# A change to a kernel

A Trainium2 kernel in raw Bass. Each change is traced through the code before it is run; then its result is given, and at the end why.

## The inputs

From the reference program:

~~~python
D_MODEL = 1024
BATCH = 1
SEQ = 1024
DEPTH = 1
CHUNK = 64
Q_BLOCK = 128
GMLP_BLOCK = 128
A_GROUPS = 4
A_GDIM = 64
A_WIDTH = A_GROUPS * A_GDIM
B_HEADS = 4
B_QK_DIM = 64
B_V_DIM = 2 * B_QK_DIM
B_WIDTH = B_HEADS * B_V_DIM
C_HEADS = 4
C_HEAD_DIM = 64
C_WIDTH = C_HEADS * C_HEAD_DIM
IDX_HEADS = 8
IDX_DIM = 32
TOPK_MAX = 256
MIX_WIDTH = A_WIDTH + B_WIDTH + C_WIDTH
FFN_HIDDEN = -(-8 * D_MODEL // (3 * 256)) * 256
OFF_A_U = 0
OFF_A_V = OFF_A_U + A_WIDTH
OFF_B_Q = OFF_A_V + A_WIDTH
OFF_B_K = OFF_B_Q + B_HEADS * 2 * B_QK_DIM
OFF_B_V = OFF_B_K + B_HEADS * 2 * B_QK_DIM
OFF_C_Q = OFF_B_V + B_WIDTH
OFF_C_K = OFF_C_Q + C_WIDTH
OFF_C_V = OFF_C_K + C_WIDTH
OFF_I_Q = OFF_C_V + C_WIDTH
OFF_I_K = OFF_I_Q + IDX_HEADS * IDX_DIM
OFF_I_W = OFF_I_K + IDX_DIM
IN_WIDTH = OFF_I_W + IDX_HEADS
DEEPNORM_ALPHA = (2 * DEPTH) ** 0.25
DEEPNORM_BETA = (8 * DEPTH) ** -0.25
LN_EPS = 1e-5
A_HEADS = 8
A_HEAD_DIM = D_MODEL // 16
A_WIDTH_2 = A_HEADS * A_HEAD_DIM
def setup_inputs(seed=0):
    out = dict(first_inputs(seed))
    for name, value in second_inputs(seed + 1).items():
        if name != "x":
            out[name + "_2"] = value
    return out
def setup_inputs(seed=0):
    import zlib
    import numpy as np
    out = dict(_drawn_inputs(seed))
    spreads = {}
    factors = {'gmlp_b_s': 3.56,
     'gmlp_ln_g': 7.953,
     'gmlp_ln_b': 29.178,
     'lam_q1': 57.376,
     'lam_k2': 98.488,
     'diff_subln_g': 3.348,
     'ln2_b': 2.683,
     'g_mix_post_2': 3.891,
     'g_ff_pre_2': 3.719,
     'g_ff_post_2': 4.078,
     'b_f_2': 64.0,
     'pool_scale_2': 3.222,
     'lam_k1': 5.859}
    for name, (base, spread) in spreads.items():
        noise = np.random.default_rng([zlib.crc32(name.encode()), seed]).standard_normal(out[name].shape)
        drawn = base * np.exp(spread * noise) if base else spread * noise
        out[name] = jnp.asarray(drawn.astype(out[name].dtype))
    for name, factor in factors.items():
        out[name] = (out[name] * factor).astype(out[name].dtype)
    return out
~~~

## The kernel

This version passes the check below. Parts that the changes do not touch are left out, as marked.

~~~python
from contextlib import ExitStack
import concourse.bass as bass
from concourse import mybir
F32 = mybir.dt.float32
F32R = mybir.dt.float32r
I32 = mybir.dt.int32
BF16 = mybir.dt.bfloat16
ALU = mybir.AluOpType
ACT = mybir.ActivationFunctionType
AX = mybir.AxisListType
P = 128
S = 1024
D = 1024
NB = S // P
KT = D // P
FH = 2816
FT = FH // P
FF = 4096
FFT = FF // P
# ... lines 20 to 32 left out
RING, PARTS = 4, 3
HALF_PARTS = 2 * PARTS
SCORE_UNITS = [(b, h) for b in range(2, NB) for h in range(8)]
HALVES = (0, 1)
PLAIN1, PLAIN2 = 2, 4
SEVENS1, SEVENS2 = FT - 2 * PLAIN1, (FFT - 2 * PLAIN2) // 2
STORED1 = 16 + 16 * (PLAIN1 + SEVENS1 // 2)
def whole(n, dmas=1):
    return [(dmas, False)] * n
def split(n):
# ... lines 43 to 56 stand in the diff
    "cv": (whole(4, 2), [None, None, None, 3]),
# ... lines 58 to 79 left out
    "out2": (split(8), [None, None, None, 7]),
# ... lines 81 to 104 stand in the diff
        self.slot_before, self.part_before, self.halves = {}, {}, {}
        loads, uses, parts = [0] * RING, [0] * RING, [0] * PARTS
        pairs, fulls = [0] * 4, [0] * 4
        slot_free, half_free = [None] * RING, [None] * HALF_PARTS
        n_loads = n_parts = n_units = n_halves = 0
        for stage, i in ORDER:
            chunks, units = STAGES[stage] if stage != "idx" else IDX[i]
            self.pairs_at[stage, i] = list(pairs)
            for c, (dmas, kind) in enumerate(chunks):
                s, q = n_loads % RING, n_halves // 2 % PARTS
                loads[s] += 16 * dmas
                self.chunks[stage, i, c] = (s, loads[s], uses[s], q, parts[q], n_parts, kind)
                self.slot_before[stage, i, c] = slot_free[s]
# ... lines 118 to 123 stand in the diff
                if kind:
# ... lines 125 to 136 left out
            for u, chunk in enumerate(units):
                own = PAIRS_OF.get((stage, i))
                p = own[u % len(own)] if own else n_units % 4
                fulls[p] += chunk is None
# ... lines 141 to 146 stand in the diff
        return self.chunks[stage, i, c][1]
    def slot_uses(self, stage, i, c):
        return self.chunks[stage, i, c][2]
    def part(self, stage, i, c):
        return self.chunks[stage, i, c][3]
    def part_uses(self, stage, i, c):
        return self.chunks[stage, i, c][4]
    def half(self, stage, n):
        return self.halves[stage, n][0]
    def splits_before(self, stage, i, c):
        return self.chunks[stage, i, c][5]
    def pair(self, stage, i, u):
        return self.units[stage, i, u][0]
    def pair_uses(self, stage, i, u):
        return self.units[stage, i, u][1]
    def full(self, stage, i, u):
        p, _, chunk, fulls = self.units[stage, i, u]
        if chunk is None:
            return "psum_full", p, fulls
        s, _, uses, q, part_uses, _, is_split = self.chunks[stage, i, chunk]
        return ("parts_used", q, part_uses + 1) if is_split else ("weights_used", s, uses + 1)
def program(nc, t, out):
    L = Ledger()
    with ExitStack() as ctx:
        def sem(name):
            return ctx.enter_context(nc.semaphore(name))
        KB = 256
        END = 186 * KB
        arena = ctx.enter_context(nc.sbuf_tensor("arena", [P, END], F32))
# ... lines 176 to 186 left out
        def rounded(name, kb, *dims):
            return nc.alloc_sbuf_tensor_at(name, [P, *dims], F32R, offset=arena_base + kb * 1024)
# ... lines 189 to 225 left out
        w_high, w_low = w_parts[:, :, 0, :], w_parts[:, :, 1, :]
# ... lines 227 to 253 left out
        row_gain, row_gain2 = view(136, 2, 512), view(140, 2, 512)
        diag, diag2 = view(152, D), view(156, D)
        junk2 = view(152, D)
        y2_at, x2_at = view(32, KT, S), view(64, KT, S)
# ... lines 258 to 262 left out
        h2_first = alias("h2_first", 144, 2, 4, 512)
# ... lines 264 to 272 stand in the diff
        ident = small("ident", P, P)
# ... lines 274 to 277 left out
        at = [0]
# ... lines 279 to 293 left out
        rstd, nmr, ssq = cut(NB), cut(NB), cut(NB)
# ... lines 295 to 302 left out
        PS = ctx.enter_context(nc.psum_tensor("PS", [P, 8, 512], F32))
        def pair(p):
            return PS[:, 2 * p:2 * p + 2, :]
# ... lines 306 to 310 left out
        x3_dram = nc.dram_tensor("x3_spill", [S, D], F32).ap()
        hid1_dram = nc.dram_tensor("hid1_spill", [FT, P, S], F32).ap()
        hid2_dram = nc.dram_tensor("hid2_spill", [FFT, P, S], F32).ap()
        weights_loaded = [sem(f"weights_loaded{s}") for s in range(RING)]
# ... lines 315 to 317 left out
        psum_full = [sem(f"psum_full{p}") for p in range(4)]
        psum_free = [sem(f"psum_free{p}") for p in range(4)]
        dve_chain = sem("dve_chain")
        act_chain = sem("act_chain")
        pool_chain = sem("pool_chain")
        tile_moved = [sem(f"tile_moved{b}") for b in range(NB)]
        x_loaded, hid_stored, x1_stored = tile_moved, tile_moved[4:6], tile_moved[6:8]
# ... lines 325 to 349 left out
        x1_low_made, rows_back, y_moved = sem("x1_low_made"), sem("rows_back"), sem("y_moved")
        t_summed, t_high, t_made = sem("t_summed"), sem("t_high"), sem("t_made")
# ... lines 352 to 358 stand in the diff
# ... lines 359 to 372 left out
        x3_made, out_made, out_stored = sem("x3_made"), sem("out_made"), sem("out_stored")
        class Sevens:
            def __init__(self, stage, g0, t0, n, x_high, x_low, t_high, t_low, temps, sums):
                self.stage, self.n, self.sums = stage, n, sums
                self.first, self.shared, self.c00, self.c01, self.c10, self.c11 = temps
                b00, b10, b11 = ((slice(4 * r, 4 * r + 4), slice(512 * h, 512 * h + 512)) for r, h in ((0, 0), (1, 0), (1, 1)))
# ... lines 379 to 385 stand in the diff
                return [ring[:, L.slot(self.stage, g, c), 512 * h:512 * h + 512] for c in range(2) for h in range(2)]
            def raw(self, n):
                g, m = divmod(n, 7)
                a00, a01, _, a11 = self.quarters(g)
                s1, s2, s3, s4 = self.sums
                return (a00, s2, s1, s3, a01, s4, a11)[m]
            def part(self, n):
                q, e = divmod(L.half(self.stage, n), 2)
                return w_high[:, q, 512 * e:512 * e + 512], w_low[:, q, 512 * e:512 * e + 512]
            def bank(self, n):
                return (n + 6) % 8
            def product(self, g, m):
# ... lines 398 to 404 left out
            def pair_free(self, eng, p):
                for n in range(7 * self.n - 8, 7 * self.n):
                    if self.bank(n) // 2 == p:
                        self.bank_free(eng, n)
# ... lines 409 to 442 left out
            def pool(self, pool, g):
# ... lines 444 to 453 left out
                pool.tensor_tensor(s3, a00, a10, ALU.subtract).then_inc(self.summed, 1)
                pool.wait_ge(self.summed, sums + 2)
                pool.tensor_tensor(s4, a01, s2, ALU.subtract).then_inc(self.summed, 1)
                for n in range(7 * g, 7 * g + 7):
                    high, low = self.part(n)
                    pool.wait_ge(self.split_high, splits + n + 1)
# ... lines 460 to 470 stand in the diff
                dve.wait_ge(self.first_kept, self.g0 + g + 1)
# ... lines 472 to 478 left out
# ... lines 479 to 484 stand in the diff
            def __init__(self, stage, n0, sums, n_k, sevens, hidden, back, high, low):
                self.stage, self.sums, self.n_k, self.sevens, self.hidden = stage, sums, n_k, sevens, hidden
                self.back, self.high, self.low = back, high, low
                self.n0, self.split_high, self.split_low = n0, hid_high, hid_low
            def sp(self, sp, n, stored, value):
                h, k = divmod(n, self.n_k)
                self.sevens.after(sp, self.sevens.n - 1, 4)
                if n >= 4:
                    sp.wait_ge(self.split_low, self.n0 + n - 3)
                sp.wait_ge(stored, value)
                sp.dma_start(self.back[:, n % 4, :], self.hidden[k, :, half_of(h)]).then_inc(tile_moved[n % 4], 16)
            def act(self, act, n):
                act.wait_ge(tile_moved[n % 4], 16 * ((self.n0 + n) // 4 + 2))
                if n >= 4:
                    act.wait_ge(parts_used[L.part(self.stage, n - 4, 0)], L.part_uses(self.stage, n - 4, 0) + 1)
                act.copy(self.high[:, n % 4, :], self.back[:, n % 4, :]).then_inc(self.split_high, 1)
            def dve(self, dve, n):
                dve.wait_ge(self.split_high, self.n0 + n + 1)
                dve.tensor_tensor(self.low[:, n % 4, :], self.back[:, n % 4, :], self.high[:, n % 4, :].bitcast(F32),
                                  ALU.subtract).then_inc(self.split_low, 1)
            def pe(self, pe, h, between=None):
# ... lines 506 to 527 left out
                for u in range(4):
# ... lines 529 to 534 left out
                    else:
                        mm.then_inc(psum_full[L.pair(self.sums, h, u)], 1)
                    if between is not None and u:
                        between(u - 1)
            def sum_here(self, eng, h, u):
                if u < 3:
                    unit_here(eng, self.sums, h, u)
# ... lines 542 to 547 stand in the diff
                self.name, self.paired, self.units = name, paired, units
# ... lines 549 to 564 left out
            def slot(self, u, m):
                return 2 * (u % 3) + m
# ... lines 567 to 575 left out
            def pe(self, pe, before_last=None):
                def scores(u):
                    j, b = self.units[u]
                    N = P * (b + 1)
# ... lines 580 to 641 left out
            def act(self, act):
                def exps(u):
                    _, b = self.units[u]
                    N = P * (b + 1)
# ... lines 646 to 673 left out
            def dve(self, dve, link, beside=None):
# ... lines 675 to 689 left out
                def combine(u):
                    _, b = self.units[u]
                    N = P * (b + 1)
# ... lines 693 to 735 left out
        def tok(b):
            return slice(b * P, (b + 1) * P)
# ... lines 738 to 763 left out
            def after(act, u):
                if u % 3 == 1 and u // 3 < groups:
                    rows_out(act, first + u // 3)
# ... lines 767 to 804 left out
            prob2, probT2, (4, 5), pool_fill, None, f_decay)
# ... lines 806 to 820 stand in the diff
            pe.wait_ge(weights_used[L.slot(stage, i, c)], L.slot_uses(stage, i, c) + 1)
        def pair_here(pe, stage, i, u):
            if L.pair_uses(stage, i, u):
                pe.wait_ge(psum_free[L.pair(stage, i, u)], L.pair_uses(stage, i, u))
        def freed(eng, stage, i, u):
            eng.wait_ge(psum_free[L.pair(stage, i, u)], L.pair_uses(stage, i, u) + 1)
        def all_pairs_free(eng, stage, i=0):
# ... lines 828 to 830 left out
        def unit_here(eng, stage, i, u):
            kind, n, value = L.full(stage, i, u)
            eng.wait_ge({"weights_used": weights_used, "parts_used": parts_used, "psum_full": psum_full}[kind][n], value)
        def strip(of, b):
            return of[:, 2 * (b % 4):2 * (b % 4) + 2, 512 * (b // 4):512 * (b // 4) + 512]
        def half_of(h):
            return slice(512 * h, 512 * h + 512)
# ... lines 838 to 869 left out
        def by_token(pe, stage, source, width=512):
# ... lines 871 to 891 left out
        def turn_tiles(pe, stage, i, source, apart=1):
# ... lines 893 to 899 left out
        def feature_tile(pe, stage, i, c, u, bank, h, x_high, x_low, tile_here=None, order=range(KT)):
# ... lines 901 to 911 left out
        def feature_tiles_split(pe, stage, i, h, x_high, x_low, tile_here=None):
# ... lines 913 to 920 left out
        def out_product(pe, stage, h, x_high, x_low, at, tile_here=None):
# ... lines 922 to 936 left out
        def _(pe):
# ... lines 938 to 1043 left out
                    feature_tile(pe, "up1", j, c, c // 2, c % 2, h, x1T_high, x1T_low,
                                 (lambda k: pe.wait_ge(x1_low_made, 4 * h + k % 4 + 1)) if j % PLAIN1 == c == 0 else None,
                                 in_pairs)
            pe.wait_ge(ln_tile[0], 4)
            for i in range(4):
                turn_tiles(pe, "turn_x1", i, x1_tile, 4)
# ... lines 1050 to 1054 left out
                turn_tiles(pe, "turn_x1", i, x1_tile, 4)
            plain1(PLAIN1 - 1, (3,))
            turn_tiles(pe, "turn_x1", 7, x1_tile, 4)
# ... lines 1058 to 1063 left out
                turn_tiles(pe, "turn_h", i, x1_tile)
# ... lines 1065 to 1087 left out
                turn_tiles(pe, "turn_h", i, x1_tile)
# ... lines 1089 to 1141 left out
                    feature_tile(pe, "up2", j, c, 0, c, h, h2T_high, h2T_low,
                                 (lambda k: pe.wait_ge(h_made[1], 4 * h + k % 4 + 1)) if j % PLAIN2 == c == 0 else None,
                                 in_pairs)
            pe.wait_ge(xhat_made[1], 4)
            for i in range(4):
                turn_tiles(pe, "turn_h2", i, xhat2_tile, 4)
# ... lines 1148 to 1152 left out
                turn_tiles(pe, "turn_h2", i, xhat2_tile, 4)
            plain2(PLAIN2 - 1, (1,))
            turn_tiles(pe, "turn_h2", 7, xhat2_tile, 4)
# ... lines 1156 to 1163 stand in the diff
            def chained(ins):
                act_links[0] += 1
                ins.then_inc(act_chain, 1)
            def link():
                act.wait_ge(act_chain, act_links[0])
# ... lines 1169 to 1212 left out
            def square_sum(source, b, into):
                link()
                chained(act.activation(into, source, ACT.Square, accum_out=ssq[:, b:b + 1]))
# ... lines 1216 to 1531 left out
            def square_and_store(g, f):
# ... lines 1533 to 1535 left out
                act.dma_start(hid2_dram[2 * PLAIN2 + 2 * g + f].rearrange("p (h n) -> p h n", h=2), hid2_out[:, f]
                              ).then_inc(hid_stored[f], 16)
            def second_tile(g):
                sevens2.sums_here(act, g, 7)
                act.wait_ge(hid_stored[1], STORED1 + 16 * (PLAIN2 + g))
                act.activation(hid2_out[:, 1, 0, :], sevens2.c10, ACT.Relu).then_inc(combined_taken, 1)
# ... lines 1542 to 1547 stand in the diff
                if g:
# ... lines 1549 to 1551 left out
                sevens2.sums_here(act, g, 5)
# ... lines 1553 to 1591 stand in the diff
        @block.vector
        def _(dve):
            def link():
                links[0] += 1
                dve.wait_ge(dve_chain, links[0])
            def do(ins):
                ins.then_inc(dve_chain, 1)
                link()
# ... lines 1600 to 1615 left out
            for n, (b, h) in enumerate(SCORE_UNITS):
                N = P * (b + 1)
# ... lines 1618 to 1663 left out
            for n, b in enumerate(blocks):
                N = P * (b + 1)
# ... lines 1666 to 1827 left out
            def rms_mean(r, h):
                dve.wait_ge(rms_sum[r], h + 1)
                dve.tensor_scalar(rstd[:, 4 * h:4 * h + 4], ssq[:, 4 * h:4 * h + 4], 1.0 / D, EPS_RMS, ALU.mult, ALU.add
                                  ).then_inc(rms_var[r], 1)
            def rms_recip(r, h):
                dve.wait_ge(rms_sqrt[r], h + 1)
                dve.reciprocal(rstd[:, 4 * h:4 * h + 4], rstd[:, 4 * h:4 * h + 4]).then_inc(rms_rstd[r], 1)
# ... lines 1835 to 2090 left out
            dve.wait_ge(t_summed, 6)
# ... lines 2092 to 2141 stand in the diff
        @block.gpsimd
        def _(pool):
            def split_weight(stage, i, c):
                s, q = L.slot(stage, i, c), L.part(stage, i, c)
                pool.wait_ge(weights_loaded[s], L.loaded(stage, i, c))
# ... lines 2147 to 2153 left out
            def split_weights(stage, i):
                for c, (_, is_split) in enumerate(STAGES[stage][0]):
                    if is_split:
                        split_weight(stage, i, c)
# ... lines 2158 to 2166 left out
            def do(ins):
                links[0] += 1
                ins.then_inc(pool_chain, 1)
                pool.wait_ge(pool_chain, links[0])
# ... lines 2171 to 2258 left out
            pool.wait_ge(x3_made, NB)
# ... lines 2260 to 2267 stand in the diff
            def slot_free(stage, i, c):
                before = L.slot_before[stage, i, c]
                if before is not None:
                    kind, n, value = before
# ... lines 2272 to 2278 stand in the diff
                slot_free(stage, i, c)
# ... lines 2280 to 2285 left out
            def row_tile_load(stage, i, c, w, k):
                slot_free(stage, i, c)
                load(stage, i, c, ring[:, L.slot(stage, i, c), :], w[k * P:(k + 1) * P, :])
# ... lines 2289 to 2322 left out
                    feature_tile_load("up1", j, c, t["w_gu"][0], (j % PLAIN1) * 2 * P + (c // 2) * P + (c % 2) * FH)
            for g in range(SEVENS1):
                for c in range(2):
                    feature_tile_load("seven1", g, c, t["w_gu"][0], (2 * PLAIN1 + g) * P + c * FH)
# ... lines 2327 to 2332 left out
                    row_tile_load("down1", n, 0, t["w_down"][0], n % FT)
# ... lines 2334 to 2362 left out
            for j in range(2 * PLAIN2):
                for c in range(2):
                    feature_tile_load("up2", j, c, t["w_ff1_2"][0], (j % PLAIN2) * 2 * P + c * P)
# ... lines 2366 to 2391 stand in the diff
        'g_mix_pre_2', 'g_mix_post_2', 'g_ff_pre_2', 'g_ff_post_2', 'w_in_2', 'b_f_2', 'w_pool_2', 'pool_scale_2',
# ... lines 2393 to 2406 left out
~~~

## The check

Each version is built for the chip and then run in the instruction-level simulator with its race detector on. The run must end, and the outputs must be finite and agree with the reference within bounds. A version can fail by a data race, a semaphore race, a deadlock, NaN or inf, wrong values, a read of memory that it has not written, or a refusal by the build. The simulator fills memory that was never written with NaN and refuses most reads of bytes that still belong to an earlier tile.

## Change 1, to the kernel above

~~~diff
--- before.py
+++ after.py
@@ -43,14 +43,15 @@
     return [(1, True)] * n
 def sevens(n):
     return [(1, "seven")] * n
-def ffn_order(plain, seven, out, down, turns, n_plain, n_seven, n_down, end):
+def ffn_order(plain, seven, turns, n_plain, n_seven):
     order = [(plain, j) for j in range(n_plain)]
     order += [(turns, i) for i in range(4, NB)]
     order += [(plain, n_plain + j) for j in range(n_plain)]
-    order += [(seven, g) for g in range(n_seven)]
-    for h in range(2):
-        order += [(out, h)] + [(down, h * n_down + k) for k in range(n_down)]
-    return order + end
+    return order + [(seven, g) for g in range(n_seven)]
+WEIGHT_SUMS, HIDDEN_SUMS = (2, 3, 5, 6), (2, 3, 4, 5)
+QUARTER_LOADS = (1, 1, 1, 1, 1, 2, 1)
+def down_steps(n_k):
+    return [(QUARTER_LOADS[p], "down") for p in range(7) for _ in range(n_k)]
 STAGES = {
     "turn_x": ([], [None] * 4),
     "cqk": (whole(2), [0, 1]),
@@ -81,24 +82,29 @@
     "turn_h2": ([], [None]),
     "up2": (split(2), [1]),
     "seven2": (sevens(2), []),
-    "sum2": ([], [None, None, None, "own"]),
-    "down2": (split(1), []),
+    "sum2": ([], ["own", "own"]),
+    "down2": (down_steps(FFT // 2), []),
     "end": ([], []),
 }
 ORDER = [("turn_x", 0), ("idx", 0), ("turn_x", 1), ("idx", 1), ("cv", 0), ("cqk", 0), ("score", 0), ("cqk", 1), ("auv", 0), ("turn_ws", 0),
          ("bqk", 0), ("bqk", 1), ("bv", 0), ("gmlp", 0), ("ada", 0), ("turn_mix", 0), ("out1", 0), ("turn_mod", 0), ("out1", 1)]
 ORDER += [("turn_x1", b) for b in range(4)]
-ORDER += ffn_order("up1", "seven1", "sum1", "down1", "turn_x1", PLAIN1, SEVENS1, FT, [("turn_h", i) for i in range(4)])
+ORDER += ffn_order("up1", "seven1", "turn_x1", PLAIN1, SEVENS1)
+for half in HALVES:
+    ORDER += [("sum1", half)] + [("down1", half * FT + k) for k in range(FT)]
+ORDER += [("turn_h", i) for i in range(4)]
 ORDER += [("qk2", 0), ("v2", 0)] + [("turn_h", b) for b in range(4, NB)]
 ORDER += [("z2", 0), ("fl2", 0), ("z2", 1), ("fl2", 1), ("qk2", 1), ("v2", 1)]
 ORDER += [("branch", 0), ("branch", 1), ("rows", 0)]
 ORDER += [("branch", k) for k in range(2, KT)] + [("out2", 0)] + [("branch", KT + k) for k in range(KT)] + [("out2", 1)]
 ORDER += [("turn_h2", b) for b in range(4)]
-ORDER += ffn_order("up2", "seven2", "sum2", "down2", "turn_h2", PLAIN2, SEVENS2, FFT, [])
+ORDER += ffn_order("up2", "seven2", "turn_h2", PLAIN2, SEVENS2)
+ORDER += [("sum2", p) for p in range(7)] + [("down2", 0)]
 ORDER += [("end", 0)]
 IDX = [(whole(2), [0, 1]), (whole(1, 4), [0])]
 PAIRS_OF = {("branch", 0): (0, 1, 2), ("turn_x", 1): (2, 3), ("idx", 1): (2,), ("cqk", 0): (3,), ("score", 0): (0, 1, 2), ("cqk", 1): (0, 1),
-            **{(stage, i): (p,) for stage in ("turn_x1", "turn_h2") for i, p in ((4, 0), (5, 3), (6, 1), (7, 0))}}
+            **{(stage, i): (p,) for stage in ("turn_x1", "turn_h2") for i, p in ((4, 0), (5, 3), (6, 1), (7, 0))},
+            **{("sum2", p): (2 * (p % 2), 2 * (p % 2) + 1) for p in range(7)}}
 class Ledger:
     def __init__(self):
         self.chunks, self.units, self.pairs_at = {}, {}, {}
@@ -118,6 +124,13 @@
                 n_loads += 1
                 if kind == "seven":
                     slot_free[s] = ("low", stage, 7 * i + (5, 7)[c])
+                    continue
+                if kind == "down":
+                    slot_free[s] = ("low", stage, c + 1)
+                    r = n_halves % HALF_PARTS
+                    self.halves[stage, c] = (r, half_free[r])
+                    half_free[r] = ("product", stage, c + 1)
+                    n_halves += 1
                     continue
                 uses[s] += 1
                 slot_free[s] = ("used", s, uses[s])
@@ -141,6 +154,7 @@
                 self.units[stage, i, u] = (p, pairs[p], chunk, fulls[p])
                 pairs[p] += 1
                 n_units += 1
+        self.fulls = fulls
     def slot(self, stage, i, c):
         return self.chunks[stage, i, c][0]
     def loaded(self, stage, i, c):
@@ -264,9 +278,14 @@
         hid2_out = view(128, 2, 2, 512)
         temps2 = [view(144 + 2 * n, 512) for n in range(6)]
         sums2 = [view(kb, 512) for kb in (136, 138, 156, 158)]
-        hid2_back = view(32, 4, 512)
-        hid2_high, hid2_low = rounded("hid2_high", 40, 4, 512), rounded("hid2_low", 48, 4, 512)
-        x3_at = view(96, KT, S)
+        hid2_back = view(48, 4, 2, 512)
+        hid2_high, hid2_low = rounded("hid2_high", 32, 4, 512), rounded("hid2_low", 40, 4, 512)
+        hid2_sums = view(64, FFT // 2, 512)
+        rows96, rows0 = view(96, KT, S), view(0, KT, S)
+        ff2_sums = [(rows96 if j < KT else rows0)[:, j % KT, 512:1024] for j in range(FFT // 2)]
+        x3_back = [(rows96 if b < 4 else rows0)[:, 2 * (b % 4):2 * (b % 4) + 2, 0:512] for b in range(NB)]
+        y3 = view(128, NB, D)
+        gained = view(64, 4, 2, 512)
         junk3 = view(184, 512).bitcast(BF16)
         ada_row, c_wide, ada_col = view(137.5, 2, 512), view(166, KT, 32), view(64, 4, P)
         ring = small("ring", P, 4, 1024)
@@ -352,7 +371,7 @@
         products, weights_summed = sem("products"), sem("weights_summed")
         half_high, half_low = sem("half_high"), sem("half_low")
         first_kept, combined, combined_taken, hid_done = sem("first_kept"), sem("combined"), sem("combined_taken"), sem("hid_done")
-        hid_high, hid_low = sem("hid_high"), sem("hid_low")
+        hid_high, hid_low, hid_summed = sem("hid_high"), sem("hid_low"), sem("hid_summed")
         x2_stored, x2_back = sem("x2_stored"), sem("x2_back")
         rms_sum = [sem(f"rms_sum{r}") for r in range(4)]
         rms_var = [sem(f"rms_var{r}") for r in range(4)]
@@ -379,7 +398,7 @@
                 plain = [(x_high[:, k, at], x_low[:, k, at]) for k, at in (b00, b10, b11)]
                 t1, t2, t3, t4 = zip(t_high, t_low)
                 self.tokens = [plain[0], t2, t1, t3, plain[1], plain[2], t4]
-                self.g0, self.t0 = g0, t0
+                self.g0, self.t0, self.p0 = g0, t0, 7 * g0
                 self.products, self.summed, self.split_high, self.split_low = products, weights_summed, half_high, half_low
                 self.first_kept, self.combined, self.taken = first_kept, combined, combined_taken
             def quarters(self, g):
@@ -460,11 +479,13 @@
                     pool.tensor_tensor(low, self.raw(n), high.bitcast(F32), ALU.subtract).then_inc(self.split_low, 1)
             def after(self, eng, g, m):
                 eng.wait_ge(self.products, 7 * (self.g0 + g) + m)
+            def after_step(self, eng, value):
+                eng.wait_ge(self.products, self.p0 + value)
             def sums_here(self, eng, g, m):
                 eng.wait_ge(self.combined, 7 * (self.g0 + g) + m)
             def taken_here(self, eng, n):
                 eng.wait_ge(self.taken, self.t0 + n)
-            def dve(self, dve, g, per_group):
+            def dve(self, dve, g, per_group, before_last=None):
                 def add(out, a, m):
                     self.after(dve, g, m + 1)
                     dve.tensor_tensor(out, a, self.product(g, m), ALU.add).then_inc(self.combined, 1)
@@ -479,6 +500,8 @@
                 add(self.c11, self.c10, 2)
                 add(self.c00, self.first, 4)
                 add(self.c01, self.c01, 5)
+                if before_last is not None:
+                    before_last()
                 self.sums_here(dve, g, 4)
                 add(self.c10, self.c10, 6)
         class Down:
@@ -542,6 +565,205 @@
                 else:
                     n = (h + 1) * self.n_k - 1
                     eng.wait_ge(parts_used[L.part(self.stage, n, 0)], L.part_uses(self.stage, n, 0) + 1)
+        class DownSevens:
+            def __init__(self, stage, out, n_k, before, p0, s0, n0, moved0, hidden, back, high, low, left, right):
+                self.stage, self.out, self.n_k, self.before, self.hidden = stage, out, n_k, before, hidden
+                self.p0, self.s0, self.n0, self.moved0 = p0, s0, n0, moved0
+                self.back, self.high, self.low, self.left, self.right = back, high, low, left, right
+                self.n = 7 * n_k
+                self.moved, self.summed = {}, {}
+                moved, sums = [0] * 4, [0, 0]
+                for n in range(self.n):
+                    p = n // n_k
+                    moved[n % 4] += 16 * (2 if p in (2, 5) else 1)
+                    self.moved[n] = moved[n % 4]
+                    for side, which in enumerate((WEIGHT_SUMS, HIDDEN_SUMS)):
+                        sums[side] += p in which
+                        self.summed[side, n] = sums[side]
+            def after_step(self, eng, value):
+                eng.wait_ge(products, self.p0 + value)
+            def half_here(self, eng, n):
+                part_here(eng, L.halves[self.stage, n][1])
+            def weights_raw(self, n, e=0):
+                return ring[:, L.slot(self.stage, 0, n), 512 * e:512 * e + 512]
+            def weights(self, n):
+                p, j = divmod(n, self.n_k)
+                return self.right[j] if p in (0, 2, 3, 6) else self.weights_raw(n)
+            def tokens(self, n):
+                p, j = divmod(n, self.n_k)
+                return self.left[:, j, :] if p in HIDDEN_SUMS else self.back[:, n % 4, 0, :]
+            def part(self, n):
+                q, e = divmod(L.half(self.stage, n), 2)
+                return w_high[:, q, 512 * e:512 * e + 512], w_low[:, q, 512 * e:512 * e + 512]
+            def load_weights(self, sp, n, w, slot_free):
+                p, j = divmod(n, self.n_k)
+                slot_free(self.stage, 0, n)
+                if n == 0:
+                    self.before.after(sp, self.before.n - 1, 3)
+                if n == 4:
+                    self.before.after(sp, self.before.n - 1, 6)
+                def quarter(r, c, dst):
+                    at = (r * self.n_k + j) * P
+                    sp.dma_start(dst, w[at:at + P, 512 * c:512 * c + 512]
+                                 ).then_inc(weights_loaded[L.slot(self.stage, 0, n)], 16)
+                if p == 0:
+                    quarter(0, 0, self.right[j])
+                elif p in (1, 6):
+                    quarter(1, 0, self.weights_raw(n))
+                elif p == 2:
+                    quarter(0, 1, self.weights_raw(n))
+                else:
+                    quarter(1, 1, self.weights_raw(n))
+                    if p == 5:
+                        quarter(0, 1, self.weights_raw(n, 1))
+            def load_hidden(self, sp, n, stored):
+                p, j = divmod(n, self.n_k)
+                if n >= 4:
+                    sp.wait_ge(hid_low, self.n0 + n - 3)
+                if n < 2 * self.n_k:
+                    stored(sp, n)
+                def quarter(h, r, dst):
+                    sp.dma_start(dst, self.hidden[r * self.n_k + j, :, half_of(h)]).then_inc(tile_moved[n % 4], 16)
+                if p == 2:
+                    quarter(1, 1, self.left[:, j, :])
+                h, r = ((0, 0), (0, 1), (1, 0), (0, 0), (0, 1), (0, 0), (1, 1))[p]
+                quarter(h, r, self.back[:, n % 4, 0, :])
+                if p == 5:
+                    quarter(1, 0, self.back[:, n % 4, 1, :])
+            def hidden_here(self, eng, n):
+                eng.wait_ge(tile_moved[n % 4], self.moved0 + self.moved[n])
+            def act(self, act, n):
+                p = n // self.n_k
+                if p in HIDDEN_SUMS:
+                    act.wait_ge(hid_summed, self.summed[1, n])
+                else:
+                    self.hidden_here(act, n)
+                if n >= 4:
+                    self.after_step(act, n - 3)
+                else:
+                    self.before.after(act, self.before.n - 1, 3)
+                act.copy(self.high[:, n % 4, :], self.tokens(n)).then_inc(hid_high, 1)
+                if p in WEIGHT_SUMS:
+                    act.wait_ge(weights_summed, self.s0 + self.summed[0, n])
+                else:
+                    weights_here(act, self.stage, 0, n)
+                self.half_here(act, n)
+                act.copy(self.part(n)[0], self.weights(n)).then_inc(half_high, 1)
+            def add_hidden(self, dve, n):
+                if n >= self.n or n // self.n_k not in HIDDEN_SUMS:
+                    return
+                p, j = divmod(n, self.n_k)
+                self.hidden_here(dve, n)
+                s, raw = self.left[:, j, :], self.back[:, n % 4, :, :]
+                if p > 2:
+                    dve.wait_ge(hid_low, self.n0 + n - self.n_k + 1)
+                if p == 2:
+                    ins = dve.tensor_tensor(s, s, raw[:, 0, :], ALU.add)
+                elif p == 3:
+                    ins = dve.tensor_tensor(s, s, raw[:, 0, :], ALU.subtract)
+                elif p == 4:
+                    ins = dve.tensor_tensor(s, raw[:, 0, :], s, ALU.subtract)
+                else:
+                    ins = dve.tensor_tensor(s, raw[:, 0, :], raw[:, 1, :], ALU.subtract)
+                ins.then_inc(hid_summed, 1)
+            def dve(self, dve, n):
+                self.add_hidden(dve, n + 1)
+                dve.wait_ge(hid_high, self.n0 + n + 1)
+                dve.tensor_tensor(self.low[:, n % 4, :], self.tokens(n), self.high[:, n % 4, :].bitcast(F32),
+                                  ALU.subtract).then_inc(hid_low, 1)
+            def add_weights(self, pool, n):
+                if n >= self.n or n // self.n_k not in WEIGHT_SUMS:
+                    return
+                p, j = divmod(n, self.n_k)
+                weights_here(pool, self.stage, 0, n)
+                t, raw = self.right[j], self.weights_raw(n)
+                pool.wait_ge(half_low, self.p0 + (n - 1 if p == 5 else j + 1 if p == 2 else
+                                                  (2 * self.n_k if p == 3 else 3 * self.n_k) + j + 1))
+                if p == 5:
+                    ins = pool.tensor_tensor(raw, raw, self.weights_raw(n, 1), ALU.subtract)
+                elif p == 6:
+                    ins = pool.tensor_tensor(t, t, raw, ALU.subtract)
+                else:
+                    ins = pool.tensor_tensor(t, raw, t, ALU.subtract)
+                ins.then_inc(weights_summed, 1)
+            def pool(self, pool):
+                for n in range(self.n):
+                    self.add_weights(pool, n + 1)
+                    pool.wait_ge(half_high, self.p0 + n + 1)
+                    high, low = self.part(n)
+                    pool.tensor_tensor(low, self.weights(n), high.bitcast(F32), ALU.subtract).then_inc(half_low, 1)
+            def pe(self, pe):
+                last = self.n_k - 3
+                def step_here(n):
+                    pe.wait_ge(half_low, self.p0 + n + 1)
+                    pe.wait_ge(hid_low, self.n0 + n + 1)
+                def tile(n, u):
+                    p, j = divmod(n, self.n_k)
+                    high, low = self.part(n)
+                    at = slice(u * P, u * P + P)
+                    x_high, x_low = self.high[:, n % 4, at], self.low[:, n % 4, at]
+                    for i, (x, w) in enumerate(((x_high, high), (x_high, low), (x_low, high))):
+                        mm = pe.matmul(PS[:, 4 * (p % 2) + u, :], x, w, start=(j == 0 and i == 0),
+                                       stop=(j == self.n_k - 1 and i == 2))
+                    return mm
+                for n in range(6 * self.n_k + last):
+                    p, j = divmod(n, self.n_k)
+                    step_here(n)
+                    for u in range(4):
+                        if j == 0 and u % 2 == 0:
+                            pair_here(pe, self.out, p, u // 2)
+                            if p < 2:
+                                self.before.pair_free(pe, L.pair(self.out, p, u // 2))
+                        mm = tile(n, u)
+                    mm.then_inc(products, 1)
+                ends = range(6 * self.n_k + last, self.n)
+                for n in ends:
+                    step_here(n)
+                for u in range(4):
+                    for n in ends:
+                        mm = tile(n, u)
+                        if u == 3:
+                            mm.then_inc(products, 1)
+                    if u < 3:
+                        mm.then_inc(psum_full[u], 1)
+            def product_here(self, eng, p):
+                self.after_step(eng, (p + 1) * self.n_k)
+            def banks(self, p, i):
+                return pair(L.pair(self.out, p, i))
+            def drained(self, eng, p, i):
+                eng.wait_ge(psum_free[L.pair(self.out, p, i)], L.pair_uses(self.out, p, i) + 1)
+            def drain(self, dve, p, y, link):
+                self.product_here(dve, p)
+                for i in range(2):
+                    u, bank, free = slice(2 * i, 2 * i + 2), self.banks(p, i), psum_free[L.pair(self.out, p, i)]
+                    q = {(h, c): y[:, 4 * h + 2 * i:4 * h + 2 * i + 2, 512 * c:512 * c + 512] for h in range(2) for c in range(2)}
+                    c00, c01, c10, c11 = q[0, 0], q[0, 1], q[1, 0], q[1, 1]
+                    if p == 0:
+                        dve.tensor_copy(c10, bank).then_inc(free, 1)
+                    elif p == 1:
+                        self.drained(dve, 0, i)
+                        dve.tensor_tensor(c00, c10, bank, ALU.add).then_inc(free, 1)
+                    elif p == 2:
+                        dve.tensor_copy(c11, bank).then_inc(free, 1)
+                    elif p == 3:
+                        self.drained(dve, 1, i)
+                        dve.tensor_tensor(c10, c10, bank, ALU.add).then_inc(free, 1)
+                        self.drained(dve, 2, i)
+                        self.drained(dve, 3, i)
+                        dve.tensor_tensor(c11, c11, c10, ALU.add).then_inc(dve_chain, 1)
+                        link()
+                    elif p == 4:
+                        dve.tensor_tensor(c01, c11, bank, ALU.add).then_inc(free, 1)
+                    elif p == 5:
+                        self.drained(dve, 4, i)
+                        dve.tensor_tensor(c11, c11, bank, ALU.add).then_inc(dve_chain, 1)
+                        link()
+                        dve.tensor_tensor(c10, c10, bank, ALU.add).then_inc(free, 1)
+            def bank_here(self, eng, u, full):
+                if u < 3:
+                    eng.wait_ge(psum_full[u], full[u] + 1)
+                else:
+                    self.after_step(eng, self.n)
         class Attention:
             def __init__(self, name, paired, units, q, k, v, bias, dest, prob, probT, turn_banks,
                          fill=None, after=None, more=None):
@@ -806,15 +1028,16 @@
         sevens1 = Sevens("seven1", 0, 0, SEVENS1, x1T_high, x1T_low, tx1_high, tx1_low, temps1, sums1)
         sevens2 = Sevens("seven2", SEVENS1, 2 * SEVENS1, SEVENS2, h2T_high, h2T_low, th2_high, th2_low, temps2, sums2)
         down1 = Down("down1", 0, "sum1", FT, sevens1, hid1_dram, hid1_back, hid1_high, hid1_low)
-        down2 = Down("down2", 2 * FT, "sum2", FFT, sevens2, hid2_dram, hid2_back, hid2_high, hid2_low)
-        sevens_of = {"seven1": sevens1, "seven2": sevens2}
+        down2 = DownSevens("down2", "sum2", FFT // 2, sevens2, 7 * (SEVENS1 + SEVENS2), 4 * (SEVENS1 + SEVENS2), 2 * FT,
+                           16 * (1 + FT // 2), hid2_dram, hid2_back, hid2_high, hid2_low, hid2_sums, ff2_sums)
+        by_sevens = {"seven1": sevens1, "seven2": sevens2, "down2": down2}
         def part_here(eng, before):
             if before is not None:
                 kind, n, value = before
                 if kind == "part":
                     eng.wait_ge(parts_used[n], value)
                 else:
-                    sevens_of[n].after(eng, 0, value)
+                    by_sevens[n].after_step(eng, value)
         def weights_here(pe, stage, i, c):
             pe.wait_ge(weights_loaded[L.slot(stage, i, c)], L.loaded(stage, i, c))
         def split_here(pe, stage, i, c):
@@ -1156,8 +1379,7 @@
             for j in range(PLAIN2, 2 * PLAIN2):
                 plain2(j, range(2))
             sevens2.pe(pe, 4)
-            down2.pe(pe, 0)
-            down2.pe(pe, 1)
+            down2.pe(pe)
         act_links = [0]
         @block.scalar
         def _(act):
@@ -1542,6 +1764,7 @@
                 act.activation(hid2_out[:, 1, 1, :], sevens2.c11, ACT.Relu).then_inc(combined_taken, 1)
                 square_and_store(g, 1)
             for g in range(SEVENS2):
+                last = g == SEVENS2 - 1
                 sevens2.keep_first(act, g)
                 sevens2.high(act, 7 * g + 6)
                 sevens2.high(act, 7 * g + 7)
@@ -1553,39 +1776,46 @@
                 act.wait_ge(hid_stored[0], STORED1 + 16 * (PLAIN2 + g))
                 act.activation(hid2_out[:, 0, 0, :], sevens2.c00, ACT.Relu).then_inc(combined_taken, 1)
                 sevens2.high(act, 7 * g + 10)
+                if last:
+                    for n in range(2):
+                        down2.act(act, n)
                 sevens2.sums_here(act, g, 6)
                 act.activation(hid2_out[:, 0, 1, :], sevens2.c01, ACT.Relu).then_inc(combined_taken, 1)
                 square_and_store(g, 0)
                 sevens2.high(act, 7 * g + 11)
                 sevens2.high(act, 7 * g + 12)
+            down2.act(act, 2)
             second_tile(SEVENS2 - 1)
             def y3_sums():
-                for u in range(4):
-                    freed(act, "sum2", 0, u)
-                    square_sum(strip(x2_at, u), u, junk3.rearrange("p (a n) -> p a n", a=2))
+                for i in range(2):
+                    down2.drained(act, 4, i)
+                for b in range(4):
+                    square_sum(y3[:, b, :], b, junk3)
                 sums_done(3)
-            for n in range(2 * FFT):
+            K2 = FFT // 2
+            for n in range(3, down2.n):
                 down2.act(act, n)
-                if n == FFT + 4:
+                if n == 5 * K2 + 6:
                     y3_sums()
-                if n == FFT + 6:
+                if n == 5 * K2 + 9:
                     rms_sqrt_half(3, 0)
-                if n == FFT + 14:
-                    for b in range(4):
-                        act.wait_ge(out_made, b + 1)
-                        act.dma_start(out[0, tok(b), :].rearrange("p (a n) -> p a n", a=2), strip(x2_at, b)
-                                      ).then_inc(out_stored, 16)
+                if n == 6 * K2 + 6:
+                    for i in range(2):
+                        down2.drained(act, 5, i)
+                    for b in range(4, NB):
+                        if b > 4:
+                            act.wait_ge(rms_sum[3], b - 3)
+                        act.activation(junk3[:, 0:512], y3[:, b, 512:1024], ACT.Square, accum_out=nmr[:, b:b + 1]
+                                       ).then_inc(rms_sum[3], 1)
+            for b in range(4):
+                act.wait_ge(out_made, b + 1)
+                act.dma_start(out[0, tok(b), :], y3[:, b, :]).then_inc(out_stored, 16)
             for u in range(4):
                 b = 4 + u
-                down2.sum_here(act, 1, u)
-                p = L.pair("sum2", 1, u)
-                for half, into in enumerate((ssq, nmr)):
-                    if half:
-                        act.wait_ge(y_moved, 4 + 2 * u + 1)
-                    if u or half:
-                        act.wait_ge(rms_sum[3], 1 + 2 * u + half)
-                    act.activation(junk3[:, 0:512], PS[:, 2 * p + half, :], ACT.Square, accum_out=into[:, b:b + 1]
-                                   ).then_inc(rms_sum[3], 1)
+                act.wait_ge(y_moved, 4 + u + 1)
+                act.wait_ge(rms_sum[3], 5 + u)
+                act.activation(junk3[:, 0:512], y3[:, b, 0:512], ACT.Square, accum_out=ssq[:, b:b + 1]
+                               ).then_inc(rms_sum[3], 1)
                 act.wait_ge(rms_var[3], u + 2)
                 act.activation(rstd[:, b:b + 1], rstd[:, b:b + 1], ACT.Sqrt, scale=1.0 / D).then_inc(rms_sqrt[3], 1)
         links = [0]
@@ -2092,50 +2322,58 @@
             third_and_fourth(th2_raw, h2_first)
             dve.wait_ge(t_summed, 8)
             low_t(1, (2, 1, 3, 4), th2_low, th2_raw, th2_high)
+            def first_lows():
+                for n in range(2):
+                    down2.dve(dve, n)
             for g in range(SEVENS2):
-                sevens2.dve(dve, g, 4)
+                sevens2.dve(dve, g, 4, first_lows if g == SEVENS2 - 1 else None)
             def finished(b):
                 dve.wait_ge(rms_rstd[3], 1)
                 dve.wait_ge(rows_back, 2 * 16 * NB)
-                do(dve.scalar_tensor_tensor(out=strip(x2_at, b), in0=strip(x2_at, b), scalar=rstd[:, b:b + 1],
-                                            in1=row_gain2, op0=ALU.mult, op1=ALU.mult))
-                dve.tensor_tensor(strip(x2_at, b), strip(x2_at, b), strip(x3_at, b), ALU.add).then_inc(out_made, 1)
-            sevens2.after(dve, SEVENS2 - 1, 4)
-            for n in range(2 * FFT):
+                do(dve.scalar_tensor_tensor(out=y3[:, b, :], in0=y3[:, b, :], scalar=rstd[:, b:b + 1],
+                                            in1=row_gain2.rearrange("p a n -> p (a n)"), op0=ALU.mult, op1=ALU.mult))
+                dve.tensor_tensor(y3[:, b, :].rearrange("p (a n) -> p a n", a=2),
+                                  y3[:, b, :].rearrange("p (a n) -> p a n", a=2), x3_back[b], ALU.add).then_inc(out_made, 1)
+            K2 = FFT // 2
+            for n in range(2, down2.n):
                 down2.dve(dve, n)
-                if n == FFT + 2:
+                if n == K2 + 3:
+                    for slot in range(2):
+                        dve.wait_ge(hid_stored[slot], STORED1 + 16 * (PLAIN2 + SEVENS2))
+                if n % K2 == 3 and n > K2:
+                    down2.drain(dve, n // K2 - 1, y3, link)
+                if n == 5 * K2 + 8:
+                    rms_mean(3, 0)
+                if n == 5 * K2 + 11:
+                    rms_recip(3, 0)
+                if 6 * K2 + 4 <= n < 6 * K2 + 8:
+                    finished(n - 6 * K2 - 4)
+                if n == 6 * K2 + 9:
+                    dve.wait_ge(rms_sum[3], 5)
                     for u in range(4):
-                        p = L.pair("sum2", 0, u)
-                        down2.sum_here(dve, 0, u)
-                        dve.tensor_copy(strip(x2_at, u), pair(p)).then_inc(psum_free[p], 1)
-                if n == FFT + 5:
-                    rms_mean(3, 0)
-                if n == FFT + 7:
-                    rms_recip(3, 0)
-                if FFT + 9 <= n < FFT + 13:
-                    finished(n - FFT - 9)
-            def last_gain(u):
-                p, y = L.pair("sum2", 1, u), strip(x2_at, 4 + u)
-                down2.sum_here(dve, 1, u)
-                dve.tensor_tensor(y[:, 1, :], PS[:, 2 * p + 1, :], row_gain2[:, 1, :], ALU.mult).then_inc(y_moved, 1)
-                dve.wait_ge(rms_sum[3], 1 + 2 * u + 1)
-                dve.tensor_tensor(y[:, 0, :], PS[:, 2 * p, :], row_gain2[:, 0, :], ALU.mult).then_inc(y_moved, 1)
+                        do(dve.tensor_tensor(gained[:, u, 1, :], y3[:, 4 + u, 512:1024], row_gain2[:, 1, :], ALU.mult))
+            def last_sum(u):
+                y = y3[:, 4 + u, 0:512]
+                down2.bank_here(dve, u, L.fulls)
+                dve.tensor_tensor(y, y, PS[:, u, :], ALU.subtract).then_inc(y_moved, 1)
+                dve.wait_ge(y_moved, 4 + u + 1)
+                do(dve.tensor_tensor(gained[:, u, 0, :], y, row_gain2[:, 0, :], ALU.mult))
             def last_mean(u):
                 b = 4 + u
-                dve.wait_ge(rms_sum[3], 1 + 2 * u + 2)
+                dve.wait_ge(rms_sum[3], 5 + u + 1)
                 dve.tensor_scalar(rstd[:, b:b + 1], ssq[:, b:b + 1], nmr[:, b:b + 1], D * EPS_RMS, ALU.add, ALU.add
                                   ).then_inc(rms_var[3], 1)
             def last_out(u):
                 b = 4 + u
                 dve.wait_ge(rms_sqrt[3], u + 2)
                 do(dve.reciprocal(rstd[:, b:b + 1], rstd[:, b:b + 1]))
-                dve.wait_ge(y_moved, 4 + 2 * u + 2)
-                dve.scalar_tensor_tensor(out=strip(x2_at, b), in0=strip(x2_at, b), scalar=rstd[:, b:b + 1],
-                                         in1=strip(x3_at, b), op0=ALU.mult, op1=ALU.add).then_inc(out_made, 1)
-            last_gain(0)
+                dve.scalar_tensor_tensor(out=y3[:, b, :].rearrange("p (a n) -> p a n", a=2), in0=gained[:, u],
+                                         scalar=rstd[:, b:b + 1], in1=x3_back[b], op0=ALU.mult, op1=ALU.add
+                                         ).then_inc(out_made, 1)
+            last_sum(0)
             last_mean(0)
             for u in range(1, 4):
-                last_gain(u)
+                last_sum(u)
                 last_out(u - 1)
                 last_mean(u)
             last_out(3)
@@ -2260,8 +2498,7 @@
             pool.wait_ge(t_summed, 8)
             for g in range(SEVENS2):
                 sevens2.pool(pool, g)
-            for n in range(2 * FFT):
-                split_weights("down2", n)
+            down2.pool(pool)
         @block.sync
         def _(sp):
             w1, w2 = t["w_in"][0], t["w_in_2"][0]
@@ -2272,7 +2509,7 @@
                     if kind == "used":
                         sp.wait_ge(weights_used[n], value)
                     else:
-                        sp.wait_ge(half_low, 7 * sevens_of[n].g0 + value)
+                        sp.wait_ge(half_low, by_sevens[n].p0 + value)
             def load(stage, i, c, dst, src):
                 sp.dma_start(dst, src).then_inc(weights_loaded[L.slot(stage, i, c)], 16)
             def feature_tile_load(stage, i, c, w, column):
@@ -2366,26 +2603,22 @@
             for g in range(SEVENS2):
                 for c in range(2):
                     feature_tile_load("seven2", g, c, t["w_ff1_2"][0], (2 * PLAIN2 + 2 * g + c) * P)
-            def hidden2(n):
-                h, k = divmod(n, FFT)
-                slot, nth = (h * PLAIN2 + k // 2) % 2, (h * PLAIN2 + k // 2) // 2 + 1
+            def hidden2(sp, n):
+                k = n
+                slot, nth = k // 2 % 2, (PLAIN2 + k // 2) // 2 + 1
                 if k >= 2 * PLAIN2:
                     slot, nth = k % 2, PLAIN2 + (k - 2 * PLAIN2) // 2 + 1
-                down2.sp(sp, n, hid_stored[slot], STORED1 + 16 * nth)
-            for n in range(2 * FFT + 2):
-                if n < 2 * FFT:
-                    row_tile_load("down2", n, 0, t["w_ff2_2"][0], n % FFT)
-                if n >= 2:
-                    hidden2(n - 2)
-                if n == 7:
-                    sevens2.after(sp, SEVENS2, 0)
+                sp.wait_ge(hid_stored[slot], STORED1 + 16 * nth)
+            for n in range(down2.n):
+                down2.load_weights(sp, n, t["w_ff2_2"][0], slot_free)
+                down2.load_hidden(sp, n, hidden2)
+                if n == FFT:
                     for b in range(NB):
-                        sp.dma_start(strip(x3_at, b), x3_dram[tok(b), :].rearrange("p (a n) -> p a n", a=2)
+                        sp.dma_start(x3_back[b], x3_dram[tok(b), :].rearrange("p (a n) -> p a n", a=2)
                                      ).then_inc(rows_back, 16)
             for b in range(4, NB):
                 sp.wait_ge(out_made, b + 1)
-                sp.dma_start(out[0, tok(b), :].rearrange("p (a n) -> p a n", a=2), strip(x2_at, b)
-                             ).then_inc(out_stored, 16)
+                sp.dma_start(out[0, tok(b), :], y3[:, b, :]).then_inc(out_stored, 16)
             sp.wait_ge(out_stored, 16 * NB)
 _INS = ['x', 'w_in', 'gmlp_w_s', 'gmlp_b_s', 'gmlp_ln_g', 'gmlp_ln_b', 'lam_q1', 'lam_k1', 'lam_q2', 'lam_k2',
         'diff_subln_g', 'w_out', 'ln1_g', 'ln1_b', 'w_gu', 'w_down', 'ln2_g', 'ln2_b', 'c_2', 'w_ada_2', 'b_ada_2',
~~~

### Trace

1. The hunks in order.
 - Schedule: `down_steps` gives 7 × 16 = 112 "down" loads; `sum2` becomes seven products on pairs (0,1) or (2,3).
 - Ledger: the "down" kind keeps slots and halves; `self.fulls` is kept.
 - Layout: `hid2_high`, `hid2_low`, `hid2_back`, `hid2_sums`, `ff2_sums`, `x3_back`, `y3`, `gained` are new or moved in the arena.
 - Semaphore `hid_summed`; `p0` and `after_step` in `Sevens`; hook `before_last`.
 - Class `DownSevens`: loads, high/low splits, sums, matmuls, drains.
 - PE, ACT, DVE, Pool and SP bodies call it; the final norm reads `y3` in place of `strip(x2_at, ..)`.

2. Is the algebra right? Weights: p2 makes `raw - t` = B01−B00, p3 B11−T1, p5 B11−B01, p6 T2−B10. Tokens: p2 A10+A11, p3 S1−A00, p4 A01−S2, p5 A00−A10, p6 A11. Drain: c10=M0, c00=M0+M1, c11=M2, c10+=M3, c11+=c10, c01=c11+M4, c11+=M5, c10+=M5, and last c10−=M6. This is the seven-product scheme with the right signs. Closed.

3. Do the counts fit? FT=22, so `moved0` = 16·(1+11) = 192. The old wait for n=0 was 16·((44+0)//4+2) = 208, which equals 192+16. For p=2 and p=5 there are two hidden DMAs, and `moved` adds 32. Weight loads per step match `QUARTER_LOADS`, with two only at p=5. Closed.

4. Can the start deadlock? DVE runs `first_lows` after six `combined` increments of the last group. ACT needs count 5 before `c00`, then runs `down2.act` 0 and 1 before `sums_here(act, g, 6)`. DVE's wait on `hid_high` is therefore met without the seventh sum. ACT's `second_tile` needs 7, which DVE gives after the two lows. Pool's p=5 sum waits for `half_low` ≥ p0+n−1, that is lows 0..n−2; called before low n−1, these are already issued. No cycle shows.

5. PSUM. Product p uses banks 4·(p%2)+u, and the ledger gives pairs 2·(p%2) and the next, the same banks. `pair_here` waits for the drain of p−2, since every drain increments `psum_free` once per pair (p3 and p5 on the c10 add). The last product stops bank u before `psum_full[u]`, and bank 3 is covered by `after_step(eng, self.n)`. `L.fulls` counts only `None` units, and "own" is not counted. Closed.

6. The new hidden buffers. `hid2_high` is 32–40 KB, `hid2_low` 40–48, `hid2_back` 48–64 and `hid2_sums` 64–96. They are disjoint. `ff2_sums` takes columns 512:1024 and `x3_back` columns 0:512 of the same rows, also disjoint. `gained` is 64–80; at n=105 the product is p=6, whose tokens come from `back`, so the sums are dead. Where the seventh-group tokens lie under these views is left out, so the early waits of 3 and 6 products cannot be checked fully.

7. `y3 = view(128, NB, D)` is 8 × 4 KB = 128–160 KB. Who else lives there? `hid2_out` is 128–136; DVE waits both `hid_stored` at n=19, and the first write below 144 KB is the drain of p=1 at n=35. `temps2` covers 144–156 and `sums2` covers 136–140 and 156–160. The first drain, at n=19, waits product 0, whose sixteen steps need ACT and Pool work issued after the sevens. These are dead by then.

8. Between `sums2` at 138 and `temps2` at 144 is a gap, 140–144. The printed line `row_gain, row_gain2 = view(136, 2, 512), view(140, 2, 512)` puts `row_gain2` exactly there: 2 × 512 × 4 = 4 KB. Row b=3 of `y3` starts at 128+12 = 140 KB and ends at 144. Is `row_gain2` dead? No: `finished` passes `in1=row_gain2.rearrange(...)`, the `gained` products read `row_gain2[:, 1, :]`, and `last_sum` reads `row_gain2[:, 0, :]`.

9. Is it refilled? From the p=1 drain on, the printed bodies of SP, ACT, PE, Pool and DVE contain no write of it; the `rows_back` loads beside `down2` bring only the x3 rows. So drain p=1, i=1 writes c00 into rows 2 and 3, columns 0:512, over `row_gain2[:, 0, :]`; drain p=4 writes c01 over `row_gain2[:, 1, :]`. `finished(0)` at n=100 then scales by product values instead of gains. The values are finite but wrong.

10. Are those reads ordered after the overwrites? The p=1 drain is waited by `self.drained(dve, 1, i)` in p=3, and p=4 by `drained(dve, 4, i)` in p=5. Up to `finished(3)` the reads are ordered, only wrong.

11. `finished(3)` at n=103: `do(...)` writes `y3[:, 3, :]` and waits; the second instruction writes it again with `.then_inc(out_made, 1)` and DVE does not wait. At n=105 DVE issues `do(dve.tensor_tensor(gained[:, 0, 1, :], y3[:, 4, 512:1024], row_gain2[:, 1, :], ALU.mult))`, reading 142–144 KB, bytes that write touches.

12. Does another wait order it? At n=104 and 105 DVE waits `hid_high`. `act(105)` waits products up to 103 steps (index 102), which rests on lows up to index 102; the low of 103 itself was issued before `finished(3)`. Pool's and ACT's weight halves do not depend on `out_made`. `rms_sum[3]` ≥ 5 is reached with ACT's square sums of rows 4–7, gated by `drained(act, 5, i)`, before that write. So nothing orders the write before the read. The Trainium skill's Vector page says the pipeline drain does not make a same-engine read-after-write safe. It also says one intervening DVE op removed the stale read in its measurement, so the bytes may be fresh in time, but no semaphore carries the order. The printed code itself waits for same-engine reads of writes many steps old (`drained`), which points to a detector that asks for such a wait.

13. Final stage: `last_sum` orders write and read with `y_moved`; `last_out` waits `dve_chain` for the reciprocal and for `gained`. These close apart from the corrupted gain.

14. Weighing: the overlap of `y3` row 3 with the live `row_gain2` is certain on every schedule. By itself it gives wrong outputs, seen only at the comparison. The same overlap makes an unordered write and read at n=103 to 105, which a detector reports during the run, before any comparison. The forecast is a data race, with wrong values close behind if the detector takes DVE's own order as enough.

Verdict before the run: it fails with a data race (chance of passing: 4 in 100).

### Result

The version failed with a data race.

~~~text
RaceCondition: Single-core race (core 0)
READ(arena) without proper synchronization with prior op WRITE(arena) which is DVE instruction #1986, but this READ is only synchronized with DVE instructions through #1985.
Prior Instruction I-20985 : DVE TensorTensor wait:S[dve_chain]>=313 out=[dt.float32@arena_set+35840:[[47616, 128], [1, 1024]]] in=[dt.float32@arena_set+35840:[[47616, 128], [1, 1024]], dt.float32@arena_set+30720:[[47616, 128], [1024, 2], [1, 512]]] op=AluOpType.add  update:S[out_made]++1
Current Instruction I-20991 : DVE TensorTensor wait:S[rms_sum3]>=5 out=[dt.float32@arena_set+16896:[[47616, 128], [1, 512]]] in=[dt.float32@arena_set+37376:[[47616, 128], [1, 512]], dt.float32@arena_set+36352:[[47616, 128], [1, 512]]] op=AluOpType.mult  update:S[dve_chain]++1
  Fil
~~~

## Trying a fix

Steps 8 to 12 found this fault: #1986 is `finished(3)`'s add into `y3` row 3 (35840 floats, 140 KB); the read at 36352 is `row_gain2[:, 1, :]`. The gains need a place outside `y3` before `drain(1)`. Loading p=5's second quarter into `left` frees the second halves of `hid2_back` for them.

~~~diff
--- before.py
+++ after.py
@@ -287,4 +287,5 @@
         y3 = view(128, NB, D)
         gained = view(64, 4, 2, 512)
+        gain2_kept = hid2_back[:, 0:2, 1, :]
         junk3 = view(184, 512).bitcast(BF16)
         ada_row, c_wide, ada_col = view(137.5, 2, 512), view(166, KT, 32), view(64, 4, P)
@@ -630,5 +631,5 @@
                 quarter(h, r, self.back[:, n % 4, 0, :])
                 if p == 5:
-                    quarter(1, 0, self.back[:, n % 4, 1, :])
+                    quarter(1, 0, self.left[:, j, :])
             def hidden_here(self, eng, n):
                 eng.wait_ge(tile_moved[n % 4], self.moved0 + self.moved[n])
@@ -665,5 +666,5 @@
                     ins = dve.tensor_tensor(s, raw[:, 0, :], s, ALU.subtract)
                 else:
-                    ins = dve.tensor_tensor(s, raw[:, 0, :], raw[:, 1, :], ALU.subtract)
+                    ins = dve.tensor_tensor(s, raw[:, 0, :], s, ALU.subtract)
                 ins.then_inc(hid_summed, 1)
             def dve(self, dve, n):
@@ -2331,6 +2332,7 @@
                 dve.wait_ge(rms_rstd[3], 1)
                 dve.wait_ge(rows_back, 2 * 16 * NB)
-                do(dve.scalar_tensor_tensor(out=y3[:, b, :], in0=y3[:, b, :], scalar=rstd[:, b:b + 1],
-                                            in1=row_gain2.rearrange("p a n -> p (a n)"), op0=ALU.mult, op1=ALU.mult))
+                do(dve.scalar_tensor_tensor(out=y3[:, b, :].rearrange("p (a n) -> p a n", a=2),
+                                            in0=y3[:, b, :].rearrange("p (a n) -> p a n", a=2), scalar=rstd[:, b:b + 1],
+                                            in1=gain2_kept, op0=ALU.mult, op1=ALU.mult))
                 dve.tensor_tensor(y3[:, b, :].rearrange("p (a n) -> p a n", a=2),
                                   y3[:, b, :].rearrange("p (a n) -> p a n", a=2), x3_back[b], ALU.add).then_inc(out_made, 1)
@@ -2339,4 +2341,5 @@
                 down2.dve(dve, n)
                 if n == K2 + 3:
+                    do(dve.tensor_copy(gain2_kept, row_gain2))
                     for slot in range(2):
                         dve.wait_ge(hid_stored[slot], STORED1 + 16 * (PLAIN2 + SEVENS2))
@@ -2352,5 +2355,5 @@
                     dve.wait_ge(rms_sum[3], 5)
                     for u in range(4):
-                        do(dve.tensor_tensor(gained[:, u, 1, :], y3[:, 4 + u, 512:1024], row_gain2[:, 1, :], ALU.mult))
+                        do(dve.tensor_tensor(gained[:, u, 1, :], y3[:, 4 + u, 512:1024], gain2_kept[:, 1, :], ALU.mult))
             def last_sum(u):
                 y = y3[:, 4 + u, 0:512]
@@ -2358,5 +2361,5 @@
                 dve.tensor_tensor(y, y, PS[:, u, :], ALU.subtract).then_inc(y_moved, 1)
                 dve.wait_ge(y_moved, 4 + u + 1)
-                do(dve.tensor_tensor(gained[:, u, 0, :], y, row_gain2[:, 0, :], ALU.mult))
+                do(dve.tensor_tensor(gained[:, u, 0, :], y, gain2_kept[:, 0, :], ALU.mult))
             def last_mean(u):
                 b = 4 + u
~~~

At n=19 the copy runs behind `hid_high`, which rests on products through p0+16, so the sevens are done with 48 to 64 KB. `do` orders the copy before `drain(1)` and every later read. In p=5 SP's wait on `hid_low` covers the old sum of step n-16, and `moved` keeps its counts. The remaining risk is a fault after #1991, in the last sums or outputs, which the race hid. That risk looks small. Chance of passing: 85 in 100.

The patched version passed the check.

The clean run confirms that the gain in `gain2_kept` survives until the last outputs and that p=5 may take its second quarter in `left`, though the version was not run on a chip. This cures the fault, since the drains no longer overwrite the gain that is read. DVE makes one more copy and waits for it before the first drain. No hunk was tested alone. The lines that fill `row_gain2`, and those that use 48 to 64 KB earlier, are left out, so for those the order of the copy rests on the clean run. The try's "#1991" is no number of the message: the read is I-20991, and its DVE number is not printed.

## Why change 1 failed

A value needs bytes that no other write touches before its last read, and a semaphore wait cannot bring back what was overwritten. Here the gain was lost to drain p=1 at n=35 and drain p=4 at n=83, long before the reported read. In the earlier kernel the outputs lay in `x2_at`, 64 to 96 KB, clear of it.

On a chip. The code makes the overwritten gains certain (not run). For the reported pair alone, the Vector page reports that one intervening DVE op removes a stale read, and two low subtractions stand between.

The trace in hindsight. The forecast was right. Steps 8 and 11 decided it, and the message prints their pair.

Step 12 miscounts: "products up to 103 steps (index 102)". `after_step(act, n - 3)` at n=105 asks for 102 steps, indices 0 to 101, so "lows up to index 102" should be 101. The conclusion stands.

Step 6 stayed open on left-out token views. Step 12's detector rule was inferred, and the message bears it out. The wrong gain of step 9 never reached a comparison in the failing run, and the patched version, which reads `gain2_kept`, agrees with the reference.

To carry over. When a change places a result in an arena view, compare its byte range with every value, constants included, that is still read after the result is written. No wait mends such an overlap. Where a read is meant to see an earlier write, check that a semaphore wait orders it, and on the same engine that a wait or an explicit drain does.
